# A change to a kernel

A Trainium2 kernel in raw Bass. Each change is traced through the code before it is run; then its result is given, and at the end why.

## The inputs

From the reference program:

~~~python
D_MODEL = 2048
BATCH = 1
SEQ = 256
DEPTH = 1
CHUNK = 64
D_MIX = D_MODEL
D_A = D_MIX // 2
D_B = D_MIX - D_A
GROUP_DIM = 64
N_GROUPS_A = D_A // GROUP_DIM
N_GROUPS_B = D_B // GROUP_DIM
CONV_A_WIDTH = 3
CONV_B_WIDTH = 31
D_IN = 3 * D_A + 2 * D_B
D_FF = 4 * D_MODEL
EPS = 1e-6
DEPTH_2 = 2
N_A_LAYERS = DEPTH_2 // 2
N_B_LAYERS = DEPTH_2 - N_A_LAYERS
RMS_EPS = 1e-6
E_A = D_MODEL
POOL_WINDOWS = (2, 4, 8, 16)
N_POOL_GROUPS = len(POOL_WINDOWS)
POOL_GROUP_DIM = E_A // N_POOL_GROUPS
HEAD_DIM = 128
HEADS_PER_GROUP = D_MODEL // HEAD_DIM
DILATED_PAIRS = ((128, 1), (512, 4), (2048, 16))
N_DIL_GROUPS = len(DILATED_PAIRS)
E_B = HEADS_PER_GROUP * HEAD_DIM
ROPE_THETA = 10000.0
NEG_INF = -1e30
_drawn_inputs = setup_inputs
def setup_inputs(seed=0):
    out = dict(first_inputs(seed))
    for name, value in second_inputs(seed + 1).items():
        if name != "x":
            out[name + "_2"] = value
    return out
def setup_inputs(seed=0):
    import zlib
    import numpy as np
    out = dict(_drawn_inputs(seed))
    spreads = {}
    factors = {'conv_b_bias': 2.733,
     'ln_b_gain': 5.51,
     'ln_b_bias': 6.906,
     'mix_post_gain': 3.548,
     'mlp_pre_gain': 4.074,
     'mlp_post_gain': 4.588,
     'norm_kv_2': 4.753,
     'norm_b_2': 4.571}
    for name, (base, spread) in spreads.items():
        noise = np.random.default_rng([zlib.crc32(name.encode()), seed]).standard_normal(out[name].shape)
        drawn = base * np.exp(spread * noise) if base else spread * noise
        out[name] = __import__('jax').numpy.asarray(drawn.astype(out[name].dtype))
    for name, factor in factors.items():
        out[name] = (out[name] * factor).astype(out[name].dtype)
    return out
~~~

## The kernel

This version passes the check below. Parts that the changes do not touch are left out, as marked.

~~~python
from contextlib import ExitStack
import numpy as np
import concourse.bass as bass
from concourse import mybir
from concourse.alu_op_type import AluOpType as ALU
F32 = mybir.dt.float32
F32R = mybir.dt.float32r
ACT = mybir.ActivationFunctionType
AX_X = mybir.AxisListType.X
P = 128
TOKENS = 256
HALVES = TOKENS // P
D = 2048
KT = D // P
D_A = D // 2
TILES_A = D_A // P
D_FF = 4 * D
# ... lines 18 to 20 left out
ROOT = D ** -0.5
HEADS = D // P
# ... lines 23 to 29 left out
BANK = 512
UNIT = 1024
RAW_SLOTS = 4
SPLIT_SLOTS = 8
NARROW = 256
WIDE = 512
SUPER = 1024
SUPERS = D_FF // SUPER
# ... lines 38 to 44 stand in the diff
CONV_OPS = 3 * TAPS_OUT
CONV_UNITS = 16
TAP_SLOTS = 4
ROW_CONV_B = 0
ROW_CONV_A = ROW_CONV_B + CONV_B
ROW_BIAS_B = ROW_CONV_A + CONV_A
ROW_LN_GAIN = ROW_BIAS_B + 1
ROW_LN_BIAS = ROW_LN_GAIN + 1
ROW_SCALE = ROW_LN_BIAS + 1
ROWS = ROW_SCALE + 2
class Signal:
    def __init__(self, sem):
        self.sem = sem
        self.count = 0
        self.values = {}
        self.counted = False
    def inc(self, *events, by=1):
        self.count += by
        for event in events:
            self.values[event] = self.count
        return self.sem, by
    def at(self, event):
        return self.sem, self.values[event] if self.counted else 1
# ... lines 68 to 72 left out
class Aside:
    def __init__(self):
        self.left = []
    def add(self, steps):
        self.left.append(steps)
    def begin(self, steps):
        next(steps)
        self.left.append(steps)
    def step(self):
        while self.left:
            try:
                next(self.left[0])
                return
            except StopIteration:
                self.left.pop(0)
    def finish(self):
        while self.left:
            self.step()
def run_all(steps):
    for _ in steps:
        pass
# ... lines 94 to 104 left out
        self.count = len(self.units)
        self.direct = False
        self.id = self.at = self.last = self.pair = self.bank = self.before = self.freed = None
def build(nc, t, out):
    ctx = ExitStack()
    with ctx:
        def sb(name, shape, dt=F32):
            return ctx.enter_context(nc.sbuf_tensor(name, shape, dt))
        signals = []
        def signal(name):
            signals.append(Signal(ctx.enter_context(nc.semaphore(name))))
            return signals[-1]
# ... lines 117 to 121 left out
        resid = sb("resid", [P, HALVES, D])
        wide_rows = sb("wide_rows", [P, HALVES, D])
        ident = sb("ident", [P, P])
        early = sb("early_tables", [P, TILES_A * ROWS + P])
        feature = early[:, 0:TILES_A * ROWS].rearrange("p (a b) -> p a b", a=TILES_A)
        mean_ones = early[:, TILES_A * ROWS:]
# ... lines 128 to 133 left out
        sumsq = sb("sumsq", [P, HALVES, 8])
        rstd = sb("rstd", [P, HALVES])
# ... lines 136 to 138 left out
        value = sb("value", [P, 2, BANK])
        banks = ctx.enter_context(nc.psum_tensor("job_banks", [P, 4, BANK], F32))
        aux = ctx.enter_context(nc.psum_tensor("aux_banks", [P, 4, BANK], F32))
        raw_ready = [signal(f"raw_ready{i}") for i in range(RAW_SLOTS)]
# ... lines 143 to 145 left out
        x_ready = [signal(f"x_ready{i}") for i in range(HALVES)]
# ... lines 147 to 151 left out
        rows_turned = signal("rows_turned")
# ... lines 153 to 155 left out
        weights_turned = signal("weights_turned")
        attended = signal("attended")
        high_done = signal("high_done")
        x_high = signal("x_high")
        part_copied = signal("part_copied")
        squared = signal("squared")
        kept = signal("kept")
# ... lines 163 to 168 stand in the diff
        centred_squared = signal("centred_squared")
        deviation = signal("deviation")
        exped = signal("exped")
        weighed = signal("weighed")
        pt_copied = signal("pt_copied")
        low_done = signal("low_done")
        x_low = signal("x_low")
        gathered = signal("gathered")
        taken = signal("taken")
        consts_made = signal("consts_made")
        mean_square = signal("mean_square")
        row_scaled = signal("row_scaled")
# ... lines 181 to 192 left out
        rstd_made = signal("rstd_made")
# ... lines 194 to 202 left out
        mix_b = [j for i in range(pairs) for j in (parts_in[4][i], parts_in[3][i])]
        mix_a = [j for i in range(pairs) for j in (parts_in[1][i], parts_in[2][i], parts_in[0][i])]
        begun = [Job(w_out, 0, TILES_A, c * WIDE, True) for c in range(EARLY)]
# ... lines 206 to 233 left out
        for job in mix_b[2:] + mix_a + group_jobs:
# ... lines 235 to 237 left out
        turns = 0
        for n, job in enumerate(order):
# ... lines 240 to 257 left out
        for job in ended + proj:
            job.freed = [(squared, (job.id, half)) for half in (0, 1)]
        for job in down[0] + vals:
# ... lines 261 to 268 left out
        for i, job in enumerate(group_jobs):
# ... lines 270 to 282 left out
        conv = wide_rows[:, 0, :].rearrange("p (j n) -> p j n", j=TILES_A)
        squares = wide_rows[:, 1, :].rearrange("p (j n) -> p j n", j=TILES_A)
# ... lines 285 to 290 left out
        silu_gate = wide_rows[:, :, :].rearrange("p h (j n) -> p (h j) n", n=TOKENS)
        key_t = resid[:, :, :].rearrange("p h (j n) -> p (h j) n", n=TOKENS)
# ... lines 293 to 296 left out
        mid = P // 2
        cos = rope[:, 0, :].unsqueeze(1).to_broadcast([P, 2, TOKENS])
        sin = rope[:, 1, :].unsqueeze(1).to_broadcast([P, 2, TOKENS])
        resid_dram = t["residual"].rearrange("(h p) n -> p h n", p=P)
        out_v = out.rearrange("b (h p) n -> p (b h) n", p=P)
        def scores_of(half):
            flat = aux[:, half:half + 2, :].rearrange("p a n -> p (a n)")[:, 0:(half + 1) * GROUPS * P]
            return flat.rearrange("p (g n) -> p g n", g=GROUPS)
# ... lines 305 to 310 stand in the diff
            return banks[:, bank, :] if bank < 4 else aux[:, bank - 2, :]
        def pair_of(job):
            return banks[:, 2 * job.pair:2 * job.pair + 2, :]
        def of_job(job):
            if job.direct:
                return bank_at(job.bank).rearrange("p (f n) -> p f n", f=2)
            return value_of(job)
        def there(e, job):
# ... lines 319 to 321 left out
        def value_of(job):
            return value[:, job.pair, :].rearrange("p (f n) -> p f n", f=2)
        def parts_of_x(buf, kts, halves):
            toks = slice(halves[0] * P, (halves[-1] + 1) * P)
            return bufs[buf][:, kts, 0, toks], bufs[buf][:, kts, 1, toks]
        BOTH = (0, 1)
        def four(c):
            return slice(4 * c, 4 * c + 4)
# ... lines 330 to 342 left out
        def sync(e):
            issued = 0
            def loads(upto):
                nonlocal issued
                while issued <= min(upto, total - 1):
                    n, slot = issued, issued % RAW_SLOTS
                    src, k = units[n]
                    dst = raw[:, slot, :].rearrange("p (k n) -> p k n", k=k)
                    if n >= RAW_SLOTS:
                        e.wait_ge(*low_done.at(n - RAW_SLOTS))
                    e.dma_start(dst, src).then_inc(*raw_ready[slot].inc(n, by=16))
                    issued += 1
            def through(job):
                loads(job.last + SPLIT_SLOTS + RAW_SLOTS - 1)
            def load_row(i, name, src):
# ... lines 358 to 367 stand in the diff
                     (staging[ROW_LN_GAIN:ROW_LN_GAIN + 1, :], t["ln_b_gain"]),
                     (staging[ROW_LN_BIAS:ROW_LN_BIAS + 1, :], t["ln_b_bias"]),
                     (staging[ROW_SCALE:ROW_SCALE + 2, :], t["scale_a_2"][0].rearrange("(a n) -> a n", a=2))]
            for dst, src in small:
                e.dma_start(dst, src).then_inc(*vectors_ready.inc("vectors", by=16))
            loads(SPLIT_SLOTS + RAW_SLOTS - 2)
            through(begun[-1])
            e.wait_ge(*x_low.at(("y_a", pairs - 1)))
            e.wait_ge(*x_low.at(("y_b", pairs - 1)))
            load_row(0, "mix_post", t["mix_post_gain"][0])
            load_row(1, "mlp_pre", t["mlp_pre_gain"][0])
# ... lines 379 to 381 left out
            load_row(0, "mlp_post", t["mlp_post_gain"][0])
            e.wait_ge(*row_scaled.at(("up", 1, 3)))
            load_row(1, "norm_a", t["norm_a_2"][0])
            through(up[1][-1])
            for dst, src in ((rope[:, :, :], t["c_rope"]), (masks[:, :, :], t["c_masks"]),
                             (counts[:, :, :], t["c_counts"])):
                e.dma_start(dst, src).then_inc(*const_ready.inc("consts", by=16))
            through(grp[-1][-1])
            e.wait_ge(*x_low.at(("pooled", N_POOL - 1)))
# ... lines 391 to 393 left out
            for i in range(HALVES):
                e.wait_ge(*squared.at(("x_a", len(proj_a) - 1, i)))
                e.dma_start(resid_dram[:, i, :], resid[:, i, :]).then_inc(*spilled[i].inc("x", by=16))
# ... lines 397 to 401 left out
            e.dma_start(resid[:, :, :], resid_dram).then_inc(*reloaded.inc("x", by=16))
            through(proj_b[-1])
            for half in range(HALVES):
                for c in (2, 0, 3, 1):
                    cols = PIECES[c]
                    e.wait_ge(*(finished if c < 2 else row_scaled).at(("final", half, c)))
                    e.dma_start(out_v[:, half, cols], wide_rows[:, half, cols]).then_inc(*stored.inc("out", by=16))
            e.wait_ge(*stored.at("out"))
        def tensor(e):
            aside = Aside()
            seen = set()
            def x_there(event):
                if event is not None and event not in seen:
                    seen.add(event)
                    e.wait_ge(*x_low.at(event))
# ... lines 417 to 421 left out
            def direct_unit(job, buf, first, u, comes):
# ... lines 423 to 430 left out
                for k in range(job.per_unit):
# ... lines 432 to 435 left out
                    for f in range(2):
                        cols = slice(f * P, (f + 1) * P)
                        e.matmul(o[:, f, :], wh[:, k, cols], xh, start=kt == 0 and f == 0, stop=False)
                        e.matmul(o[:, f, :], wh[:, k, cols], xl, start=False, stop=False)
                        made = e.matmul(o[:, f, :], wl[:, k, cols], xh, start=False,
                                        stop=kt == job.tiles - 1 and f == 1)
                made.then_inc(*unit_used.inc(n))
            def narrow_unit(job, buf, first, u, halves, low_halves, comes):
                n = job.at + u
                s = n % SPLIT_SLOTS
                wh = high[:, s, :].rearrange("p (k n) -> p k n", n=NARROW)
                wl = low[:, s, :].rearrange("p (k n) -> p k n", n=NARROW)
                x = bufs[buf]
                toks = slice(halves[0] * P, (halves[-1] + 1) * P)
                low_toks = slice(low_halves[0] * P, (low_halves[-1] + 1) * P) if low_halves else None
                e.wait_ge(*(low_done.at(n) if low_halves else high_done.at(n)))
                for k in range(job.per_unit):
                    kt = u * job.per_unit + k
                    for h in sorted(set(halves) | set(low_halves)):
                        x_there(comes(first + kt, h))
                    opens = kt == 0 and halves[0] == 0
                    for f in range(2):
                        bank = 2 * job.pair + f
                        if opens:
                            bank_free(job, f)
                        o = banks[:, bank, :].rearrange("p (a n) -> p a n", a=2)
                        if len(halves) == 2:
                            o_both, rhs = banks[:, bank, :], x[:, first + kt, :, :].rearrange("p a n -> p (a n)")
                        else:
                            o_both, rhs = o[:, :, toks], x[:, first + kt, :, toks]
                        made = e.matmul(o_both, wh[:, k, f * P:(f + 1) * P], rhs, start=opens, stop=False)
                    for f in range(2 if low_halves else 0):
                        o = banks[:, 2 * job.pair + f, :].rearrange("p (a n) -> p a n", a=2)
                        made = e.matmul(o[:, 0, low_toks], wl[:, k, f * P:(f + 1) * P], x[:, first + kt, 0, low_toks],
                                        start=False, stop=kt == job.tiles - 1)
                if halves[-1] == 1:
                    made.then_inc(*unit_used.inc(n))
            def narrow(job, buf, comes, first=0):
                for u in range(job.count):
                    if job.direct:
                        direct_unit(job, buf, first, u, comes)
# ... lines 477 to 507 stand in the diff
                soon, last = BEGUN[name]
                first_pass(two, "a", by_four(name), soon)
                next(turns)
                first_pass(two, "a", by_four(name), last)
                run_all(turns)
                second_pass(two, "a", by_four(name), soon + last)
            def wide_unit(job, buf, first, u, half, opens, closes, comes):
                n = job.at + u
                s = n % SPLIT_SLOTS
                wh = high[:, s, :].rearrange("p (k n) -> p k n", n=WIDE)
                wl = low[:, s, :].rearrange("p (k n) -> p k n", n=WIDE)
                o, x = bank_at(2 * job.pair + half), bufs[buf]
                toks = slice(half * P, (half + 1) * P)
# ... lines 521 to 524 left out
                for k in range(job.per_unit):
                    kt = u * job.per_unit + k
                    x_there(comes(first + kt, half))
# ... lines 528 to 530 left out
                    made = e.matmul(o, xl, wh[:, k, :], start=False, stop=closes and kt == job.tiles - 1)
                return made
            def wide(job, buf, comes, first=0, opens=True, closes=True):
                for u in range(job.count):
                    made = wide_unit(job, buf, first, u, 0, opens, closes, comes)
                    if u == job.count - 1:
                        made.then_inc(*unit_used.inc(("half", job.id)))
                    made = wide_unit(job, buf, first, u, 1, opens, closes, comes)
                    made.then_inc(*unit_used.inc(job.at + u))
                    aside.step()
            def wide_by_half(jobs, buf, comes, first, after_first):
                for half in range(HALVES):
                    for job in jobs:
                        for u in range(job.count):
                            made = wide_unit(job, buf, first, u, half, True, True, comes)
                            if half == 1:
                                made.then_inc(*unit_used.inc(job.at + u))
                                aside.step()
                            elif u == job.count - 1:
                                made.then_inc(*unit_used.inc(("half", job.id)))
                    if half == 0:
                        aside.begin(after_first())
            def turned(name, half, pause, each=1, before=None):
                for _ in range(pause):
                    yield
                n = wide_rows[:, half, :]
                for c in range(len(PIECES)):
                    e.wait_ge(*row_scaled.at((name, half, c)))
                    if before is not None:
                        x_there((*before, c))
                    for i in range(WIDE // P):
                        k = c * (WIDE // P) + i
                        made = e.transpose(aux[:, c, i * P:(i + 1) * P], n[:, k * P:(k + 1) * P], ident[:, :])
                    made.then_inc(*rows_turned.inc((name, half, c)))
                    if pause and (c + 1) % each == 0:
# ... lines 566 to 572 stand in the diff
                x_there(("mix", 1, 3))
                for j in range(TILES_A):
                    made = e.transpose(aux[:, 3, j * ROWS:(j + 1) * ROWS], staging[:, j * P:(j + 1) * P],
                                       ident[0:ROWS, 0:ROWS])
                made.then_inc(*features_turned.inc("features"))
            def mean_of(name, src, bank):
                e.wait_ge(*layer_normed.at(("summed", name)))
                e.matmul(aux[:, bank, 0:TOKENS], mean_ones[:, :], src, start=True, stop=True).then_inc(
                    *averaged.inc(name))
            def layer_norm():
                for _ in range(4):
                    yield
                e.wait_ge(*consts_made.at("ones"))
                mean_of("mean", squares[:, TILES_A - 1, :], 0)
                for _ in range(4):
                    yield
                mean_of("square", squares[:, 0, :], 1)
                yield
# ... lines 591 to 598 stand in the diff
                narrow(mix_b[2 * i + 1], "a", by_four("mix"))
                aside.add(convolve_pauses())
            aside.add(layer_norm())
            for job in mix_a:
                narrow(job, "a", by_four("mix"))
            def mixed_comes(k, h):
                return ("y_a", k // 2) if k < TILES_A else ("y_b", (k - TILES_A) // 2)
            for job in begun:
                if job.pair == 2:
                    x_there(("mix", 1, 2))
                    e.wait_ge(*features_made.at("features"))
                wide(job, "b", mixed_comes, 0, True, False)
            aside.finish()
            for job in ended:
                wide(job, "b", mixed_comes, TILES_A, False, True)
            def add_normed(name, half, pause):
                yield from turned(name, half, pause, 2)
# ... lines 616 to 663 left out
            def attend(head):
# ... lines 665 to 669 left out
                for half in range(HALVES):
# ... lines 671 to 677 left out
                    for g in range(GROUPS):
                        made = e.matmul(scores_of(half)[:, g, :], q[:, g, half * P:(half + 1) * P],
                                        key_t[:, head, 0:(half + 1) * P], start=True, stop=True)
                    made.then_inc(*scored.inc((head, half)))
# ... lines 682 to 686 left out
                for blk in range(3):
                    own = weights_of(min(blk, 1))[:, 0, max(blk - 1, 0) * P:max(blk, 1) * P]
                    made = e.transpose(aux[:, 3, blk * P:(blk + 1) * P], own, ident[:, :])
                made.then_inc(*weights_turned.inc(head))
                for _ in range(1 if head < HEADS - 4 else 2):
                    yield
                cols = slice(head * P, (head + 1) * P)
# ... lines 694 to 697 left out
                made = e.matmul(aux[:, 3, P:2 * P], wide_rows[:, 1, cols], pt_buf[:, 2 * P:3 * P],
                                start=False, stop=True)
                made.then_inc(*attended.inc(head))
# ... lines 701 to 723 left out
        def scalar(e):
# ... lines 725 to 727 left out
            def highs(upto):
                nonlocal highs_made
                while highs_made <= min(upto, total - 1):
                    n, r, s = highs_made, highs_made % RAW_SLOTS, highs_made % SPLIT_SLOTS
                    e.wait_ge(*raw_ready[r].at(n))
                    if n >= SPLIT_SLOTS:
                        e.wait_ge(*unit_used.at(n - SPLIT_SLOTS))
                    e.activation(high[:, s, :], raw[:, r, :], ACT.Copy).then_inc(*high_done.inc(n))
                    highs_made += 1
# ... lines 737 to 746 left out
            def part(job):
                e.wait_ge(*unit_used.at(job.last))
                part_there(job.pair)
                e.activation(part_of(job), pair_of(job)[:, :, TOKENS:2 * TOKENS], ACT.Copy).then_inc(
                    *part_copied.inc(job.id))
                part_free[job.pair] = (gathered, (job.id, 0))
            def squares_of(event, half, c, src, junk):
                e.activation(junk, src, ACT.Square, scale=ROOT, accum_out=sumsq[:, half, c:c + 1]).then_inc(*squared.inc(*event))
            def split(event, buf, kts, halves, src, scale=1.0):
                e.activation(parts_of_x(buf, kts, halves)[0], src, ACT.Copy, scale=scale).then_inc(*x_high.inc(event))
            def turned(name, half, buf, pause, each=1, free=None):
                for _ in range(pause):
                    yield
                for c in range(len(PIECES)):
                    e.wait_ge(*rows_turned.at((name, half, c)))
                    if free is not None and c == 0:
                        e.wait_ge(*unit_used.at(free))
                    split((name, half, c), buf, four(c), (half,), aux[:, c, :].rearrange("p (k n) -> p k n", n=P))
                    if pause and (c + 1) % each == 0:
                        yield
# ... lines 767 to 772 stand in the diff
            def squares_of_x(half, pieces):
# ... lines 774 to 787 stand in the diff
                e.wait_ge(*layer_normed.at(("centred", 1)))
                e.activation(squares, conv, ACT.Square).then_inc(*centred_squared.inc("all"))
                yield
                yield
                yield
                yield
                e.wait_ge(*averaged.at("square"))
                e.activation(inv, aux[:, 1, 0:TOKENS], ACT.Sqrt, bias=eps[:, 0:1]).then_inc(*deviation.inc("sqrt"))
                yield
                def split_normed(i):
                    two = slice(2 * i, 2 * i + 2)
                    e.wait_ge(*product.at(("y_b", i)))
                    split(("y_b", i), "b", slice(TILES_A + 2 * i, TILES_A + 2 * i + 2), BOTH, squares[:, two, :], 0.5)
                for i in range(pairs):
                    two = slice(2 * i, 2 * i + 2)
                    e.wait_ge(*layer_normed.at(("scaled", i)))
                    for j in (2 * i, 2 * i + 1):
                        e.activation(conv[:, j, :], conv[:, j, :], ACT.Identity, scale=column(ROW_LN_GAIN, j),
                                     bias=column(ROW_LN_BIAS, j)).then_inc(*normed.inc(j))
                    e.wait_ge(*normed.at(2 * i + 1))
                    e.activation(squares[:, two, :], conv[:, two, :], ACT.Tanh, scale=0.5).then_inc(
# ... lines 809 to 814 left out
            def convolve(i):
                tiles = (2 * i, 2 * i + 1)
                e.wait_ge(*g_made.at(i))
                if i == 0:
                    e.wait_ge(*features_made.at("features"))
# ... lines 820 to 822 left out
                for k in range(1, TAPS_OUT + 1):
# ... lines 824 to 829 left out
                    for f, j in enumerate(tiles):
                        made = e.activation(products_of(k)[:, f, :], gpad[:, j, tap:tap + TOKENS], ACT.Copy,
                                            scale=column(ROW_CONV_B + tap, j))
                    made.then_inc(*tapped.inc((i, k)))
# ... lines 834 to 837 left out
            for i in range(pairs):
# ... lines 839 to 847 left out
                e.activation(gate_tanh, of_job(gate), ACT.Tanh, scale=0.5).then_inc(*squashed.inc(("gate_b", i)))
# ... lines 849 to 853 left out
            for i in range(pairs):
# ... lines 855 to 857 left out
                if i:
                    e.wait_ge(*x_low.at(("y_a", i - 1)))
                e.activation(cvpad[:, :, CONV_A - 1:], of_job(c_job), ACT.Copy).then_inc(*kept.inc(("c", i)))
                units_of(v_job)
                for n in range(b_job.at, b_job.last + 1):
                    freed(n)
                    if n == b_job.at:
                        e.wait_ge(*product.at(("cv", i)))
                        for f in range(2):
                            e.activation(conv3[:, f, :], cvpad[:, f, 0:TOKENS], ACT.Copy,
                                         scale=column(ROW_CONV_A, 2 * i + f)).then_inc(*conv_begun.inc(("a", i, f)))
# ... lines 869 to 887 left out
            after = proj[0].at + SPLIT_SLOTS
# ... lines 889 to 910 left out
            def take_down(s, c, half):
                job, dst = down[s][c], wide_rows[:, half, PIECES[c]]
                if s == 0:
                    e.wait_ge(*unit_used.at(("half", job.id) if half == 0 else job.last))
                    e.activation(dst, banks[:, 2 * job.pair + half, :], ACT.Copy).then_inc(*kept.inc((job.id, half)))
# ... lines 916 to 939 left out
            after = down[s][2].at + SPLIT_SLOTS
# ... lines 941 to 958 left out
            for i, job in enumerate(pool_u):
# ... lines 960 to 964 left out
                if j == 0:
                    e.wait_ge(*(x_low.at(("pooled", g - 1)) if g else pads_made.at("pool")))
                e.activation(u_buf[:, 2 * j:2 * j + 2, POOL_PAD:], value_of(job), ACT.Copy).then_inc(
# ... lines 968 to 976 left out
            for kind, i, job in gates_and_groups:
# ... lines 978 to 988 left out
                e.activation(dst, value_of(job), ACT.Tanh, scale=0.5).then_inc(*squashed.inc(("pool_gate", i)))
                e.wait_ge(*product.at(("pool_gate", i)))
                for j in (2 * i, 2 * i + 1):
                    e.activation(silu_gate[:, j, :], silu_gate[:, j, :], ACT.Copy,
                                 scale=column(ROW_SCALE + j // TILES_A, j % TILES_A)).then_inc(*gate_scaled.inc(j))
# ... lines 994 to 1010 left out
            def keep_vals(c):
                job = vals[c]
                for half in range(HALVES):
                    e.wait_ge(*unit_used.at(("half", job.id) if half == 0 else job.last))
                    if c == 0:
                        e.wait_ge(*rows_turned.at(("queries", half, 3)))
                    e.activation(wide_rows[:, half, PIECES[c]], banks[:, 2 * job.pair + half, :],
                                 ACT.Copy).then_inc(*kept.inc((job.id, half)))
# ... lines 1019 to 1035 left out
            def attend(head):
# ... lines 1037 to 1045 left out
                for half in range(HALVES):
                    st, w = soft[:, half, :], weights_of(half)[:, 0, :]
                    e.wait_ge(*softened.at(("summed", head, half)))
                    e.activation(w, w, ACT.Copy, scale=st[:, 3:4]).then_inc(*weighed.inc((head, half)))
# ... lines 1050 to 1054 left out
                else:
                    e.wait_ge(*x_low.at(("grp", N_POOL - 1)))
                e.activation(pt_buf, aux[:, 3, 0:3 * P], ACT.Copy).then_inc(*pt_copied.inc(head))
# ... lines 1058 to 1075 left out
            def gated(i):
                job = gates[i]
                e.wait_ge(*gathered.at((job.id, 0)))
                e.activation(part_of(job), value_of(job), ACT.Tanh, scale=0.5).then_inc(*squashed.inc(("gate", i)))
# ... lines 1080 to 1093 left out
            def final_norm(half):
                e.wait_ge(*rstd_made.at(("final", half)))
                for c in range(2):
                    n = wide_rows[:, half, PIECES[c]]
                    e.wait_ge(*product.at(("final", half, c)))
                    e.activation(n, n, ACT.Copy, scale=rstd[:, half:half + 1]).then_inc(
# ... lines 1100 to 1109 left out
        def vector(e):
# ... lines 1111 to 1113 left out
            def lows(upto):
                nonlocal lows_made
                while lows_made <= min(upto, total - 1):
                    n, r, s = lows_made, lows_made % RAW_SLOTS, lows_made % SPLIT_SLOTS
                    e.wait_ge(*high_done.at(n))
                    e.tensor_tensor(low[:, s, :], raw[:, r, :], high[:, s, :].bitcast(F32),
                                    ALU.subtract).then_inc(*low_done.inc(n))
                    lows_made += 1
# ... lines 1122 to 1127 left out
            def gather(job):
# ... lines 1129 to 1132 left out
                e.tensor_tensor(value_of(job), pair_of(job)[:, :, 0:TOKENS], part_of(job), ALU.add).then_inc(
                    *gathered.inc((job.id, 0), (job.id, 1)))
            def split(event, buf, kts, halves, src, scale=1.0):
                hi, lo = parts_of_x(buf, kts, halves)
                e.wait_ge(*x_high.at(event))
                if scale == 1.0:
                    e.tensor_tensor(lo, src, hi.bitcast(F32), ALU.subtract).then_inc(*x_low.inc(event))
                else:
                    e.scalar_tensor_tensor(lo, src, scale, hi.bitcast(F32), ALU.mult, ALU.subtract).then_inc(
                        *x_low.inc(event))
            def mean_squares(name, half, summed):
                e.wait_ge(*squared.at(summed))
                e.wait_ge(*consts_made.at("summand"))
                e.tensor_reduce(sumsq[:, half, 7:8], sumsq[:, half, 0:len(PIECES) + 1], AX_X, ALU.add).then_inc(
                    *mean_square.inc((name, half)))
            def scale_rows(name, half, row, gain):
                h, n = resid[:, half, :], wide_rows[:, half, :]
                e.wait_ge(*rstd_made.at((name, half)))
                e.wait_ge(*row_ready[row].at(gain))
                for c, cols in enumerate(PIECES):
                    e.scalar_tensor_tensor(n[:, cols], h[:, cols], rstd[:, half:half + 1], rows[row][:, cols],
                                           ALU.mult, ALU.mult).then_inc(*row_scaled.inc((name, half, c)))
            def turned(name, half, buf, pause, each=1):
                for _ in range(pause):
                    yield
                for c in range(len(PIECES)):
                    split((name, half, c), buf, four(c), (half,), aux[:, c, :].rearrange("p (k n) -> p k n", n=P))
                    if pause and (c + 1) % each == 0:
                        yield
            e.memset(eps[:, :], EPS).then_inc(*consts_made.inc("eps"))
# ... lines 1163 to 1182 stand in the diff
                    for f in range(2):
                        j = 2 * i + f
                        if pauses_before(k, f):
                            yield
                        if k == 1:
                            e.wait_ge(*conv_begun.at(j))
                        else:
                            e.wait_ge(*conv_b_done.at(("sum", i, k - 1)))
                        e.scalar_tensor_tensor(conv[:, j, :], gpad[:, j, k:k + TOKENS], column(ROW_CONV_B + k, j),
                                               conv[:, j, :], ALU.mult, ALU.add).then_inc(*conv_b_done.inc((j, k)))
# ... lines 1193 to 1196 left out
                    e.tensor_tensor(conv[:, two, :], conv[:, two, :], products_of(k), ALU.add).then_inc(
                        *conv_b_done.inc(("sum", i, k)))
                yield
            def add_tiles(name, step, dst, a, b):
                e.tensor_tensor(squares[:, dst, :], a, b, ALU.add).then_inc(*layer_normed.inc((step, name)))
                e.wait_ge(*layer_normed.at((step, name)))
            def layer_norm():
# ... lines 1204 to 1213 left out
                for i in range(2):
                    part = conv[:, i * TILES_A // 2:(i + 1) * TILES_A // 2, :]
                    e.tensor_tensor(part, part, mean, ALU.subtract).then_inc(*layer_normed.inc(("centred", i)))
# ... lines 1217 to 1228 left out
                def scale_normed(i):
                    two = slice(2 * i, 2 * i + 2)
                    e.tensor_tensor(conv[:, two, :], conv[:, two, :], inv_twice, ALU.mult).then_inc(
                        *layer_normed.inc(("scaled", i)))
                def gate_normed(i):
                    two = slice(2 * i, 2 * i + 2)
                    e.wait_ge(*squashed.at(("y_b", i)))
                    e.scalar_tensor_tensor(squares[:, two, :], squares[:, two, :], 1.0, conv[:, two, :],
                                           ALU.add, ALU.mult).then_inc(*product.inc(("y_b", i)))
                def split_normed(i):
                    two = slice(2 * i, 2 * i + 2)
# ... lines 1240 to 1248 left out
            for i in range(pairs):
                gate, val = mix_b[2 * i:2 * i + 2]
                units_of(gate)
                if i == 0:
                    e.wait_ge(*features_turned.at("features"))
                    f = aux[:, 3, 0:TILES_A * ROWS].rearrange("p (a b) -> p a b", a=TILES_A)
                    for lo, hi, scale in ((ROW_CONV_B, ROW_CONV_A, 0.5), (ROW_CONV_A, ROW_SCALE, 1.0),
                                          (ROW_SCALE, ROWS, 0.5)):
                        e.tensor_scalar(feature[:, :, lo:hi], f[:, :, lo:hi], scale, None, ALU.mult).then_inc(
                            *features_made.inc("features"))
                    e.wait_ge(*row_scaled.at(("mix", 1, 3)))
# ... lines 1260 to 1271 left out
                e.scalar_tensor_tensor(gpad[:, 2 * i:2 * i + 2, CONV_B - 1:], gate_tanh, 1.0, of_job(val),
                                       ALU.add, ALU.mult).then_inc(*g_made.inc(i))
                aside.add(convolve(i))
            aside.add(layer_norm())
            def convolve_a(i):
                for k in range(1, CONV_A):
                    for f in range(2):
# ... lines 1279 to 1283 left out
                        e.scalar_tensor_tensor(conv3[:, f, :], cvpad[:, f, k:k + TOKENS],
                                               column(ROW_CONV_A + k, j), conv3[:, f, :],
                                               ALU.mult, ALU.add).then_inc(*conv_a_done.inc((j, k)))
            for i in range(pairs):
# ... lines 1288 to 1292 left out
                e.tensor_tensor(cvpad[:, :, CONV_A - 1:], cvpad[:, :, CONV_A - 1:], of_job(v_job),
                                ALU.mult).then_inc(*product.inc(("cv", i)))
# ... lines 1295 to 1301 left out
                e.tensor_tensor(conv3, of_job(b_job), conv3, ALU.mult).then_inc(*product.inc(("y_a", i)))
# ... lines 1303 to 1308 left out
            def take_normed(c, job, half):
                e.wait_ge(*unit_used.at(("half", job.id) if half == 0 else job.last))
                if c == 0 and half == 0:
                    e.wait_ge(*row_ready[0].at("mix_post"))
                    e.wait_ge(*x_high.at(("y_b", pairs - 1)))
                e.tensor_tensor(wide_rows[:, half, PIECES[c]], bank_at(2 * job.pair + half), rows[0][:, PIECES[c]],
                                ALU.mult).then_inc(*taken.inc((job.id, half)))
# ... lines 1316 to 1319 left out
            def add_normed(name, half, summed, meanwhile, last=None):
# ... lines 1321 to 1323 left out
                e.wait_ge(*rstd_made.at(((name, "post"), half)))
                for c, cols in enumerate(PIECES):
                    own = n[:, cols] if last is None or c < 3 else last
                    e.scalar_tensor_tensor(h[:, cols], own, rstd[:, half:half + 1], h[:, cols],
                                           ALU.mult, ALU.add).then_inc(*residual_added.inc((name, half, c)))
# ... lines 1329 to 1338 left out
            after = proj[0].at + SPLIT_SLOTS
# ... lines 1340 to 1352 left out
            def take_up(s, c):
# ... lines 1354 to 1357 left out
                e.scalar_tensor_tensor(v, v, 0.0, v, ALU.max, ALU.mult).then_inc(*product.inc(("z", s, c)))
# ... lines 1359 to 1361 left out
            def add_down(s, c, half):
                job, dst = down[s][c], wide_rows[:, half, PIECES[c]]
                if s > 0:
# ... lines 1365 to 1368 left out
                    e.tensor_tensor(dst, dst, banks[:, 2 * job.pair + half, :], ALU.add).then_inc(
# ... lines 1370 to 1399 left out
            after = down[s][2].at + SPLIT_SLOTS
# ... lines 1401 to 1603 left out
            def take_gained(c, half):
                cols = PIECES[c]
# ... lines 1606 to 1685 left out
~~~

## The check

Each version is built for the chip and then run in the instruction-level simulator with its race detector on. The run must end, and the outputs must be finite and agree with the reference within bounds. A version can fail by a data race, a semaphore race, a deadlock, NaN or inf, wrong values, a read of memory that it has not written, or a refusal by the build. The simulator fills memory that was never written with NaN and refuses most reads of bytes that still belong to an earlier tile.

## Change 1, to the kernel above

~~~diff
--- before.py
+++ after.py
@@ -38,7 +38,8 @@
 Z_TILES = SUPER // P
 PIECES = [slice(c, c + WIDE) for c in range(0, D, WIDE)]
 EARLY = 3
-LATE = 1
+WARMING = 18
+MIX_BEGUN = (0, 1, 2, 3)
 BEGUN = {"up": ((0, 4, 1, 2, 3), (5,)), "pool": ((0, 4, 1, 2), (3,))}
 MASKED = -1e30
 TAPS_OUT = 15
@@ -163,6 +164,9 @@
         conv_begun = signal("conv_begun")
         tapped = signal("tapped")
         normed = signal("normed")
+        gain_ready = signal("gain_ready")
+        gain_turned = signal("gain_turned")
+        gain_kept = signal("gain_kept")
         finished = signal("finished")
         squashed = signal("squashed")
         gate_scaled = signal("gate_scaled")
@@ -305,6 +309,7 @@
         def weights_of(half):
             lo = half * GROUPS * P
             return e_flat[:, lo:lo + (half + 1) * GROUPS * P].rearrange("p (g n) -> p g n", g=GROUPS)
+        gain_rows, gain_columns = value[0:KT, 0, 0:P], value[:, 1, 0:KT]
         def column(row, j):
             return feature[:, j, row:row + 1]
         def bank_at(bank):
@@ -358,10 +363,9 @@
                 e.dma_start(rows[i], src.partition_broadcast(P)).then_inc(*row_ready[i].inc(name, by=16))
             x_in = t["x"][0].rearrange("(h p) n -> p h n", p=P)
             e.dma_start(resid[:, 0, :], x_in[:, 0, :]).then_inc(*x_ready[0].inc("x", by=16))
-            load_row(0, "mix_pre", t["mix_pre_gain"][0])
-            loads(RAW_SLOTS - 1)
+            loads(RAW_SLOTS - 2)
             e.dma_start(resid[:, 1, :], x_in[:, 1, :]).then_inc(*x_ready[1].inc("x", by=16))
-            loads(SPLIT_SLOTS - 1)
+            loads(RAW_SLOTS)
             small = [(staging[ROW_CONV_B:ROW_CONV_B + CONV_B, :], t["conv_b_w"][0]),
                      (staging[ROW_CONV_A:ROW_CONV_A + CONV_A, :], t["conv_a_w"][0]),
                      (staging[ROW_BIAS_B:ROW_BIAS_B + 1, :], t["conv_b_bias"]),
@@ -477,31 +481,19 @@
                     else:
                         narrow_unit(job, buf, first, u, BOTH, BOTH, comes)
                     aside.step()
-            def narrow_by_half(two, buf, comes, between, after=None):
-                def low_later(job, u):
-                    return job is two[1] or u >= job.count - LATE
-                for job in two:
-                    for u in range(job.count):
-                        narrow_unit(job, buf, 0, u, (0,), () if low_later(job, u) else (0,), comes)
-                        aside.step()
-                between()
-                for job in two:
-                    for u in range(job.count):
-                        narrow_unit(job, buf, 0, u, (1,), BOTH if low_later(job, u) else (1,), comes)
-                        aside.step()
-                    if after is not None and job is two[0]:
-                        after()
             def first_pass(two, buf, comes, order):
                 for i in order:
                     job, u = two[i // two[0].count], i % two[0].count
                     narrow_unit(job, buf, 0, u, (0,), (), comes)
                     aside.step()
-            def second_pass(two, buf, comes, begun):
+            def second_pass(two, buf, comes, begun, after=None):
                 for j, job in enumerate(two):
                     for u in range(job.count):
                         halves = (1,) if j * job.count + u in begun else BOTH
                         narrow_unit(job, buf, 0, u, halves, BOTH, comes)
                         aside.step()
+                    if after is not None and job is two[0]:
+                        after()
             def narrow_past_norm(two, name):
                 turns = turned(name, 1, 1, 2, (name, 0))
                 next(turns)
@@ -566,7 +558,12 @@
                         yield
             def by_four(name):
                 return lambda k, h: (name, h, k // 4)
+            e.wait_ge(*consts_made.at("ones"))
+            for _ in range(WARMING):
+                e.matmul(banks[:, 2, 0:P], mean_ones[:, :], mean_ones[:, :], start=True, stop=True)
             e.wait_ge(*ident_ready.at("ident"))
+            e.wait_ge(*gain_ready.at("mix_pre"))
+            e.transpose(banks[:, 3, 0:KT], gain_rows, ident[0:KT, 0:KT]).then_inc(*gain_turned.inc("mix_pre"))
             run_all(turned("mix", 0, 1))
             def features():
                 e.wait_ge(*vectors_ready.at("vectors"))
@@ -591,8 +588,14 @@
                 yield
                 for _ in range(pairs):
                     yield
-            aside.begin(turned("mix", 1, 7, 4, ("mix", 0)))
-            narrow_by_half(mix_b[0:2], "a", by_four("mix"), aside.finish, features)
+            turns = turned("mix", 1, 1, 2, ("mix", 0))
+            next(turns)
+            e.wait_ge(*gain_kept.at("mix_pre"))
+            first_pass(mix_b[0:2], "a", by_four("mix"), MIX_BEGUN[:-1])
+            next(turns)
+            first_pass(mix_b[0:2], "a", by_four("mix"), MIX_BEGUN[-1:])
+            run_all(turns)
+            second_pass(mix_b[0:2], "a", by_four("mix"), MIX_BEGUN, features)
             aside.add(convolve_pauses())
             for i in range(1, pairs):
                 narrow(mix_b[2 * i], "a", by_four("mix"))
@@ -767,6 +770,8 @@
             def turned_piece(name, half, c):
                 e.wait_ge(*rows_turned.at((name, half, c)))
                 split((name, half, c), "a", four(c), (half,), aux[:, c, :].rearrange("p (k n) -> p k n", n=P))
+            e.dma_start(gain_rows, t["mix_pre_gain"][0].rearrange("(a n) -> a n", a=KT)).then_inc(
+                *gain_ready.inc("mix_pre", by=16))
             e.dma_start(ident[:, :], t["c_ident"]).then_inc(*ident_ready.inc("ident", by=16))
             e.wait_ge(*consts_made.at("ones"))
             e.activation(rstd[:, 0:1], mean_ones[:, 0:1], ACT.Tanh).then_inc(*squashed.inc("table"))
@@ -774,14 +779,34 @@
                 e.wait_ge(*x_ready[half].at("x"))
                 for c, cols in tuple(enumerate(PIECES))[pieces]:
                     squares_of([("mix", half, c)], half, c, resid[:, half, cols], wide_rows[:, half, cols])
+            def turned_with_gain(half, c):
+                e.wait_ge(*rows_turned.at(("mix", half, c)))
+                for i in range(WIDE // P):
+                    k = c * (WIDE // P) + i
+                    high_of_x = parts_of_x("a", slice(k, k + 1), (half,))[0]
+                    made = e.activation(high_of_x, aux[:, c:c + 1, i * P:(i + 1) * P], ACT.Copy,
+                                        scale=gain_columns[:, k:k + 1])
+                made.then_inc(*x_high.inc(("mix", half, c)))
             squares_of_x(0, slice(0, 2))
+            e.wait_ge(*gain_turned.at("mix_pre"))
+            e.activation(gain_columns, banks[:, 3, 0:KT], ACT.Copy).then_inc(*gain_kept.inc("mix_pre"))
             highs(0)
-            for n, _ in enumerate(turned("mix", 0, "a", 1)):
-                if n > 0:
-                    highs(min(n, RAW_SLOTS - 1))
-            squares_of_x(1, slice(0, 4))
+            e.wait_ge(*gain_kept.at("mix_pre"))
+            turned_with_gain(0, 0)
+            highs(1)
+            turned_with_gain(0, 1)
+            highs(2)
+            turned_with_gain(0, 2)
+            squares_of_x(1, slice(0, 2))
+            turned_with_gain(0, 3)
+            highs(RAW_SLOTS - 1)
+            turned_with_gain(1, 0)
+            highs(RAW_SLOTS)
+            turned_with_gain(1, 1)
+            turned_with_gain(1, 2)
+            highs(RAW_SLOTS + 1)
+            turned_with_gain(1, 3)
             highs(SPLIT_SLOTS - 1)
-            run_all(turned("mix", 1, "a", 0))
             def layer_norm():
                 for _ in range(4):
                     yield
@@ -1163,20 +1188,45 @@
             e.memset(sumsq[:, :, len(PIECES):len(PIECES) + 1], EPS).then_inc(*consts_made.inc("summand"))
             e.memset(mean_ones[:, :], 1.0 / D_A).then_inc(*consts_made.inc("ones"))
             e.wait_ge(*squashed.at("table"))
-            e.wait_ge(*x_ready[0].at("x"))
-            for c in (2, 3):
-                x = resid[:, 0, PIECES[c]]
-                e.tensor_tensor_reduce(wide_rows[:, 0, PIECES[c]], x, x, 1.0 / D, 0.0, ALU.mult, ALU.add,
-                                       sumsq[:, 0, c:c + 1]).then_inc(*mean_square.inc(("mix", 0, c)))
-            e.wait_ge(*mean_square.at(("mix", 0, 3)))
+            def squares_of_x(half, pieces):
+                e.wait_ge(*x_ready[half].at("x"))
+                for c in pieces:
+                    x = resid[:, half, PIECES[c]]
+                    e.tensor_tensor_reduce(wide_rows[:, half, PIECES[c]], x, x, 1.0 / D, 0.0, ALU.mult, ALU.add,
+                                           sumsq[:, half, c:c + 1]).then_inc(*mean_square.inc(("mix", half, c)))
+                e.wait_ge(*mean_square.at(("mix", half, pieces[-1])))
+            def scaled_by_norm(half):
+                e.wait_ge(*rstd_made.at(("mix", half)))
+                for c, cols in enumerate(PIECES):
+                    e.tensor_scalar(wide_rows[:, half, cols], resid[:, half, cols], rstd[:, half:half + 1], None,
+                                    ALU.mult).then_inc(*row_scaled.inc(("mix", half, c)))
+            def turned_with_gain(half, c):
+                e.wait_ge(*x_high.at(("mix", half, c)))
+                for i in range(WIDE // P):
+                    k = c * (WIDE // P) + i
+                    hi, lo = parts_of_x("a", slice(k, k + 1), (half,))
+                    made = e.scalar_tensor_tensor(lo, aux[:, c:c + 1, i * P:(i + 1) * P], gain_columns[:, k:k + 1],
+                                                  hi.bitcast(F32), ALU.mult, ALU.subtract)
+                made.then_inc(*x_low.inc(("mix", half, c)))
+            squares_of_x(0, (2, 3))
             mean_squares("mix", 0, ("mix", 0, 1))
-            scale_rows("mix", 0, 0, "mix_pre")
-            for n, _ in enumerate(turned("mix", 0, "a", 1)):
-                lows(min(n, RAW_SLOTS - 1))
-            mean_squares("mix", 1, ("mix", 1, 3))
-            scale_rows("mix", 1, 0, "mix_pre")
-            lows(RAW_SLOTS)
-            run_all(turned("mix", 1, "a", 0))
+            scaled_by_norm(0)
+            e.wait_ge(*gain_kept.at("mix_pre"))
+            turned_with_gain(0, 0)
+            lows(0)
+            turned_with_gain(0, 1)
+            squares_of_x(1, (2, 3))
+            turned_with_gain(0, 2)
+            mean_squares("mix", 1, ("mix", 1, 1))
+            turned_with_gain(0, 3)
+            scaled_by_norm(1)
+            turned_with_gain(1, 0)
+            lows(1)
+            turned_with_gain(1, 1)
+            lows(2)
+            turned_with_gain(1, 2)
+            lows(3)
+            turned_with_gain(1, 3)
             def convolve(i):
                 two = slice(2 * i, 2 * i + 2)
                 for k in range(1, TAPS_OUT + 1):
~~~

### Trace

1. The hunks, in order.
- Constants: `LATE` goes; `WARMING = 18` and `MIX_BEGUN = (0, 1, 2, 3)` come.
- New semaphores: `gain_ready`, `gain_turned`, `gain_kept`.
- New views: `gain_rows = value[0:16, 0, 0:128]`, `gain_columns = value[:, 1, 0:16]`.
- sync: the `mix_pre` row load goes; prefetch becomes `loads(2)`, x half 1, `loads(4)`.
- tensor: `narrow_by_half` goes; `second_pass` gains `after`.
- tensor: 18 matmuls into `banks[:, 2, 0:P]`; a transpose into `banks[:, 3, 0:KT]`.
- tensor: new schedule for `mix_b[0:2]` and `turned("mix", 1, 1, 2, ...)`.
- scalar: DMA into `gain_rows`.
- scalar: `turned_with_gain`, the copy of bank 3, half-1 squares for pieces 0 and 1 only, new `highs` order.
- vector: half-1 squares for pieces 2 and 3, `scaled_by_norm`, `turned_with_gain`, `lows` up to 3.

2. Gain path. The gain has 2048 elements, viewed as [16, 128]; the transpose gives [128, 16] fp32, so column k holds features 128k to 128k+127, matching tile `k = c*4 + i`. The chain is DMA, `gain_ready` 16, transpose, `gain_turned` 1, ScalarE copy, `gain_kept` 1. ScalarE and VectorE both execute `e.wait_ge(*gain_kept.at("mix_pre"))` before using the column. `value` is rewritten by `gather` only after job units that pass `x_there` on the `x_low` events, which follow the column's readers. Written before read, in order.

3. Banks 2 and 3. The warm matmuls wait on `consts_made` "ones", the memset of `mean_ones`, fp32 in SBUF. Could a job open on bank 3 while ScalarE copies it? TensorE waits on `gain_kept` before `first_pass`, which rules it out. Bank 2 has TensorE writers only, and the Trainium skill, "PSUM — Partial Sum Buffer", states that matmuls start and complete in program order. `opens` at `kt == 0` with `halves[0] == 0` sets `start`, so the warm data is overwritten.

4. Operands. ScalarE reads PSUM with a [128, 1] SBUF scale; shapes are [128, 1, 128] on both sides. `scalar_tensor_tensor` has one PSUM input, one SBUF input and an SBUF pointer scalar, all from partition 0. `hi` rounds gain·n, and `lo` is gain·n − hi. Legal and consistent.

5. Pass bookkeeping. `NARROW` 256 and `UNIT` 1024 give 4 k-tiles a unit, 4 units a job, units 0 to 7 in the 8 split slots, which matches `BEGUN` indices up to 5. `MIX_BEGUN` covers job 0 for half 0, high weights only. `second_pass` runs job 0 with halves (1,) and low halves `BOTH`, job 1 with `BOTH` and `opens` true. Each unit increments `unit_used` once, in `second_pass`. All products are covered.

6. Aux reuse. The half-1 transpose into `aux[:, c]` follows `x_there(("mix", 0, c))`; that `x_low` follows VectorE's four reads, which follow `x_high` on ScalarE's last activation of the four. The two readers of a bank are thus serial.

7. Semaphore values. `squared`: (0,0)=1, (0,1)=2, (1,0)=3, (1,1)=4, so `mean_squares("mix", 1, ("mix", 1, 1))` waits for 4. `mean_square`: 1, 2, reduce 3, then 4, 5, reduce 6, each reduce after the wait on the last piece. `row_ready[0]` now first counts "mix_post" at 16. `raw_ready[0]` counts unit 0 at 16 and unit 4 at 32, the latter issued after `low_done` 0. Each wait has a single meaning.

8. Deadlock walk. ScalarE `highs(0..3)` need only raw units 0 to 3; unit 3 is issued straight after x half 1. VectorE (0,2) needs ScalarE (0,2), which precedes the half-1 squares. `mean_squares` half 1 needs `squared` 4, issued before ScalarE (0,3), which needs only a half-0 transpose. TensorE runs units 0 to 2, then half-1 pieces 0 and 1, needing `row_scaled` and `x_low` (0,0), (0,1), all earlier on VectorE. ScalarE `highs(4)` needs `lows(0)`, done early. `highs(5)` needs `lows(1)`, after VectorE (1,0), after ScalarE (1,0), earlier. `highs(7)` needs `lows(2)` and `lows(3)`, both before VectorE (1,3). The producer of `rstd_made` ("mix", half) is left out. No cycle among the printed waits.

9. `low_done` 4 to 7. VectorE's opening now stops at `lows(3)`; the old one stopped at `lows(4)`. `units_of(gate)` comes next and its body is left out. The old code also needed units 5 to 7 from there before job 1 finished, and `features` runs after job 0, which needs only lows 0 to 3. Unit 4's low depends on `high_done` 4, made early, so the printed lines block nothing.

10. The new writer of `wide_rows[:, 1]`. VectorE's `squares_of_x(1, (2, 3))` writes junk to `wide_rows[:, 1, 1024:2048]`; ScalarE's `squares_of_x(1, slice(0, 2))` writes `[:, 1, 0:1024]`. The ranges are disjoint, and `scaled_by_norm(1)` overwrites both after `rstd_made`, which rests on the reduce that waited on both writers. Does anything else live in those bytes early? `staging` is defined in left-out lines. Its loads are issued on sync after `loads(RAW_SLOTS)`, that is after `low_done` 0 only; before the change they followed `loads(7)`, that is `low_done` 3.

11. What the earlier `staging` loads could overlap. Formerly `low_done` 3 came after VectorE's half-0 splits, so after all four half-0 transposes had read `wide_rows[:, 0]`. Now `lows(0)` follows `turned_with_gain(0, 0)` alone, so only `rows_turned` (0,0) is implied. If `staging` lay in `wide_rows[:, 0]` the DMAs would race with the transposes of pieces 1 to 3. The passing code has `e.wait_ge(*row_scaled.at(("mix", 1, 3)))` on VectorE after the feature scaling, whose purpose is in left-out lines. The printed aliases of `wide_rows` are `conv`, `squares` and `silu_gate`; `staging` is not among them, and its placement is not printed, so no fault follows from the printed lines.

12. Removed waits. `scale_rows` carried `row_ready[0]` "mix_pre", no longer needed. The later `load_row(0, "mix_post", ...)` still follows the `x_low` waits on y_a and y_b. `resid` half 1 is read by VectorE after its own `x_ready[1]` wait in `squares_of_x`. `features` keeps `x_there(("mix", 1, 3))` before writing `aux[:, 3]`. The removed `aside.finish` has no work left, since `turns` is driven by hand: with pause 1 and each 2, the calls give the pause, pieces 0 and 1, then pieces 2 and 3.

13. Weighing. Every new access in the printed lines has a closing wait, and the arithmetic gain·(x·rstd) equals the old product up to rounding. The riskiest printed access is the job opening on bank 3 against ScalarE's copy of the gain columns, closed by TensorE's `e.wait_ge(*gain_kept.at("mix_pre"))`. The open risk is the earlier issue of the `staging` loads, whose buffer is left out; a data race there is the most likely failure. The forecast is a pass.

Verdict before the run: it passes the check (chance of passing: 66 in 100).

### Result

The version passed the check. It also gave the right result on a Trainium2 chip.

## Why change 1 passed

A near version failed with a data race:

~~~text
PsumBankConflict: PSUM bank conflict (core 0): DVE READ(aux_banks) and the earlier Activation READ(aux_banks) both use PSUM bank 4, partitions 0-31, and nothing orders them: the earlier instruction is Activation instruction #11 and engine DVE is only synchronized with Activation instructions through #8.
Prior Instruction I-1506 : ACT Activation out=[dt.float32r@act_a_set+1536:[[8192, 128], [1, 128]]] in=[dt.float32@aux_banks_set+384:[[2048, 128], [1, 128]], 0, dt.float32@value_set+515:[[1024, 128], [1, 1]], 0] func=ActivationFunctionType.Copy  update:S[x_high]++1
[cut]
~~~

From that version to this one:

~~~diff
--- before.py
+++ after.py
@@ -785,6 +785,7 @@
                     k = c * (WIDE // P) + i
                     high_of_x = parts_of_x("a", slice(k, k + 1), (half,))[0]
-                    e.activation(high_of_x, aux[:, c:c + 1, i * P:(i + 1) * P], ACT.Copy,
-                                 scale=gain_columns[:, k:k + 1]).then_inc(*x_high.inc(("mix", half, c, i)))
+                    made = e.activation(high_of_x, aux[:, c:c + 1, i * P:(i + 1) * P], ACT.Copy,
+                                        scale=gain_columns[:, k:k + 1])
+                made.then_inc(*x_high.inc(("mix", half, c)))
             squares_of_x(0, slice(0, 2))
             e.wait_ge(*gain_turned.at("mix_pre"))
@@ -1201,8 +1202,8 @@
                                     ALU.mult).then_inc(*row_scaled.inc(("mix", half, c)))
             def turned_with_gain(half, c):
+                e.wait_ge(*x_high.at(("mix", half, c)))
                 for i in range(WIDE // P):
                     k = c * (WIDE // P) + i
                     hi, lo = parts_of_x("a", slice(k, k + 1), (half,))
-                    e.wait_ge(*x_high.at(("mix", half, c, i)))
                     made = e.scalar_tensor_tensor(lo, aux[:, c:c + 1, i * P:(i + 1) * P], gain_columns[:, k:k + 1],
                                                   hi.bitcast(F32), ALU.mult, ALU.subtract)
~~~

The most fragile place is the pair of new `turned_with_gain` functions: ScalarE and VectorE each read the same bank `aux[:, c]` in four 128-column slices. The deciding rule comes from the Trainium skill, "PSUM — Partial Sum Buffer": two engines on one bank × quadrant at once collide, read against read included, even at disjoint columns. The message applies the same rule.

Two lines keep it right. ScalarE signals once, on the last of its four activations: `made.then_inc(*x_high.inc(("mix", half, c)))`. VectorE executes `e.wait_ge(*x_high.at(("mix", half, c)))` before its loop, so its first read of the bank follows ScalarE's fourth.

The near version signalled and waited per slice, on `("mix", half, c, i)`. That orders `hi` before `lo` but not the bank. The message's prior instruction I-1506 reads `aux_banks_set+384`, which is `i * P` for i = 3 in `aux[:, 0]`, with scale `value_set+515`, that is 512 + 3, `gain_columns[:, 3:4]`. It is Activation #11, and DVE is synchronized only through #8, three earlier, the i = 0 activation. The DVE instruction is cut; it is likely the i = 0 `scalar_tensor_tensor` of piece (0, 0). The near version on a chip: not run.

The trace in hindsight. Step 6 decided it: VectorE's four reads follow `x_high` on ScalarE's last activation, so the two readers of an `aux` bank are serial. One sentence of step 11 is false: in the old code VectorE's `lows(3)` ran at n = 3 of the `turned` loop, after the split of piece 2 and before that of piece 3, so `low_done` 3 implied only the half-0 transposes of pieces 0 to 2, not all four. The `staging` loads are still issued earlier than before, so the verdict does not change. Step 13 named bank 3 and `gain_kept` as the riskiest access; the near version's failure lies instead in the `aux` reads of step 6. Steps 8 (`rstd_made`), 9 (`units_of`), 10 and 11 (`staging`) rested on left-out lines. Step 5 took `mix_b[0:2]` to be non-direct jobs of 4 units each, without the printed job definitions. The run settles, for the simulator, that the earlier `staging` loads raise no race, that lows 4 to 7 arrive, and that no wait cycle exists.

To carry over. When a change splits a whole-bank PSUM read into column slices on both ScalarE and VectorE, check that the second engine waits for the first engine's last slice of that bank, not for the matching slice.
